# A change to a kernel

A Trainium2 kernel in raw Bass. Each change is traced through the code before it is run; then its result is given, and at the end why.

## The inputs

From the reference program:

~~~python
D_MODEL = 2048
BATCH = 1
SEQ = 256
DEPTH = 1
M_HEADS = 4
M_HEAD_DIM = 256
M_WIDTH = M_HEADS * M_HEAD_DIM
M_CHUNK = 64
M_CONV = 4
A_HEADS = 8
A_HEAD_DIM = 128
A_WIDTH = A_HEADS * A_HEAD_DIM
MOBA_BLOCK = 256
MOBA_TOPK = 3
Q_CHUNK = 16
REL_BUCKETS = 32
REL_MAX_DIST = 128
N_GROUPS = 4
EXP_PER_GROUP = 8
N_EXPERTS = N_GROUPS * EXP_PER_GROUP
TOP_K_IN_GROUP = 2
D_FF_EXPERT = 256
N_BRANCH = 2
RMS_EPS = 1e-6
LN_EPS = 1e-5
IN_COLS = 4 * M_WIDTH + 2 * M_HEADS + 3 * A_WIDTH + N_BRANCH * D_MODEL
kernel_name = 'hybrid_mlstm_moba_hmoe'
_drawn_inputs = setup_inputs
def setup_inputs(seed: int = 0) -> dict:
    key = jax.random.key(seed)
    ks = jax.random.split(key, 20)
    f32 = jnp.float32
    def nrm(k, shape, scale):
        return jax.random.normal(k, shape, f32) * scale
    i_bias = nrm(ks[4], (DEPTH, M_HEADS), 0.1)
    f_bias = jnp.linspace(3.0, 6.0, M_HEADS, dtype=f32)[None, :] + nrm(ks[5], (DEPTH, M_HEADS), 0.1)
    return {
        'x': nrm(ks[0], (BATCH, SEQ, D_MODEL), 1.0),
        'norm1_g': 1.0 + nrm(ks[1], (DEPTH, D_MODEL), 0.02),
        'w_in': nrm(ks[2], (DEPTH, D_MODEL, IN_COLS), D_MODEL ** -0.5),
        'conv_w': nrm(ks[3], (DEPTH, M_CONV, 2 * M_WIDTH), M_CONV ** -0.5),
        'if_bias': jnp.concatenate([i_bias, f_bias], axis=-1),
        'mnorm_g': 1.0 + nrm(ks[6], (DEPTH, M_WIDTH), 0.02),
        'w_branch_m': nrm(ks[7], (DEPTH, M_WIDTH, D_MODEL), M_WIDTH ** -0.5),
        'w_branch_a': nrm(ks[8], (DEPTH, A_WIDTH, D_MODEL), A_WIDTH ** -0.5),
        'w_out': nrm(ks[9], (DEPTH, D_MODEL, D_MODEL), D_MODEL ** -0.5),
        'rel_bias': nrm(ks[10], (REL_BUCKETS, A_HEADS), 0.5),
        'norm2_g': 1.0 + nrm(ks[11], (DEPTH, D_MODEL), 0.02),
        'w_grp': nrm(ks[12], (DEPTH, D_MODEL, N_GROUPS), D_MODEL ** -0.5),
        'b_grp': nrm(ks[13], (DEPTH, N_GROUPS), 0.01),
        'w_exp': nrm(ks[14], (DEPTH, D_MODEL, N_EXPERTS), D_MODEL ** -0.5),
        'b_exp': nrm(ks[15], (DEPTH, N_EXPERTS), 0.01),
        'w1': nrm(ks[16], (DEPTH, N_EXPERTS, D_MODEL, D_FF_EXPERT), D_MODEL ** -0.5),
        'w3': nrm(ks[17], (DEPTH, N_EXPERTS, D_MODEL, D_FF_EXPERT), D_MODEL ** -0.5),
        'w2': nrm(ks[18], (DEPTH, N_EXPERTS, D_FF_EXPERT, D_MODEL), D_FF_EXPERT ** -0.5),
        'final_g': 1.0 + nrm(ks[19], (D_MODEL,), 0.02),
    }
def setup_inputs(seed=0):
    import zlib
    import numpy as np
    out = dict(_drawn_inputs(seed))
    spreads = {}
    factors = {'mnorm_g': 3.285, 'b_grp': 4.928, 'b_exp': 11.581, 'final_g': 8.509, 'norm2_g': 2.76}
    for name, (base, spread) in spreads.items():
        noise = np.random.default_rng([zlib.crc32(name.encode()), seed]).standard_normal(out[name].shape)
        drawn = base * np.exp(spread * noise) if base else spread * noise
        out[name] = __import__('jax').numpy.asarray(drawn.astype(out[name].dtype))
    for name, factor in factors.items():
        out[name] = (out[name] * factor).astype(out[name].dtype)
    return out
~~~

## The kernel

This version passes the check below. Parts that the changes do not touch are left out, as marked.

~~~python
from contextlib import ExitStack, contextmanager
import numpy as np
import concourse.bass as bass
from concourse import mybir
F32 = mybir.dt.float32
F32R = mybir.dt.float32r
I32 = mybir.dt.int32
ALU = mybir.AluOpType
ACT = mybir.ActivationFunctionType
AX = mybir.AxisListType
ds = bass.ds
P = 128
T = 256
TT = T // P
D = 2048
DC = D // P
# ... lines 17 to 24 left out
FF = 256
FC = FF // P
# ... lines 27 to 34 left out
HALF_K = DC // 2
# ... lines 36 to 53 left out
SLOTS = 64
PAIRS = 2 * T
CHUNKS = T // SLOTS
GROUPS_OUT = TT * D // 512
REV = 384
G1_ROW, CONV_ROW, MN_ROW = 0, DC, DC + CONV * DC
G2_ROW = MN_ROW + M_WIDTH // P
PARAM_ROWS = G2_ROW + DC
# ... lines 62 to 72 left out
class Steps:
    def __init__(self, eng, sem):
        self.eng, self.sem, self.n, self.loops = eng, sem, 0, []
    def done(self, ins):
        ins.then_inc(self.sem, 1)
# ... lines 78 to 81 left out
        self.eng.wait_ge(self.sem, value)
# ... lines 83 to 92 left out
def layer(nc, x, norm1_g, w_in, conv_w, if_bias, mnorm_g, w_branch_m, w_branch_a, w_out, rel_bias,
          norm2_g, w_grp, b_grp, w_exp, b_exp, w1, w3, w2, final_g, onehot, out):
    ctx = ExitStack()
    with ctx:
        place = {"at": 2048, "end": 229 * 1000}
        def sb(name, shape, dt=F32, at=None):
            size = int(np.prod(shape[1:])) * 4
            where = place["at"] if at is None else at
            if at is None:
                place["at"] += (size + 31) // 32 * 32
            assert where + size <= place["end"], (name, where + size)
            return nc.alloc_sbuf_tensor_at(name, shape, dt, offset=where)
        def sem(name):
            return ctx.enter_context(nc.semaphore(name))
        KB = 1024
        AT_TOK = place["at"]
        AT_ACT = AT_TOK + 24 * KB
        AT_WRAW = AT_ACT + 32 * KB
        AT_WSPLIT = AT_WRAW + 32 * KB
        AT_GATES = AT_WSPLIT + 32 * KB
        AT_QK = AT_GATES + 32 * KB
        AT_SMALL = AT_QK + 32 * KB
        place["at"] = AT_SMALL
        tok = sb("tok", [P, 3, TT, M_WIDTH], at=AT_TOK)
        act_split = sb("act_split", [P, DC, 2, T], F32R, at=AT_ACT)
        wraw = sb("wraw", [P, RAW, HALF_K, UNIT], at=AT_WRAW)
        wsplit = sb("wsplit", [P, 2, HALF_K, 2, UNIT], F32R, at=AT_WSPLIT)
        gates = sb("gates", [P, 2 * DC, T], at=AT_GATES)
        xin = sb("xin", [P, TT, D], at=AT_GATES)
        qk = sb("qk", [P, 32, T], at=AT_QK)
        br_split = sb("br_split", [P, DC, 2, T], F32R, at=AT_QK)
        x2 = sb("x2", [P, TT, D], at=AT_TOK)
        xg = sb("xg", [P, DC, PAIRS + SLOTS], at=AT_TOK + 16 * KB)
        w13 = [sb("w13_a", [P, 2, 2, HALF_K, FF], at=AT_GATES), sb("w13_b", [P, 2, 2, HALF_K, FF], at=AT_WRAW)]
        AT_W2 = (place["end"] - 16 * KB) // 32 * 32
        w2s = [[sb("w2_a0", [P, FC, D], at=AT_GATES + 32 * KB), sb("w2_b0", [P, FC, D], at=AT_WRAW + 32 * KB)],
               [sb("w2_a1", [P, FC, D], at=AT_W2), sb("w2_b1", [P, FC, D], at=AT_WRAW + 48 * KB)]]
        x2lo = sb("x2lo", [P, TT, D], F32R, at=AT_QK)
        x2hi = sb("x2hi", [P, TT, D], F32R, at=AT_QK + 16 * KB)
        fin = sb("fin", [P, TT, D], at=AT_TOK + 16 * KB)
        fin_g = sb("fin_g", [P, D], at=AT_TOK + 32 * KB)
# ... lines 134 to 137 left out
        before = sb("before", [P, P])
# ... lines 139 to 141 left out
        g2T = sb("g2T", [P, DC])
        stat = sb("stat", [P, 64])
        power = sb("power", [P, TT])
        AT_PHASE = place["at"]
# ... lines 146 to 167 left out
        AT_EARLY = AT_CONV + 20 * KB
        param_rows = sb("param_rows", [PARAM_ROWS, P], at=AT_EARLY)
        wif_raw = sb("wif_raw", [P, DC, 2 * M_HEADS], at=AT_EARLY + 512)
        wif = sb("wif", [P, DC, 2, 2 * M_HEADS], F32R, at=AT_EARLY + 1024)
# ... lines 172 to 175 left out
        pre = sb("pre", [P, 2, T + CONV - 1], at=AT_CONV + 8 * KB)
        conv = sb("conv", [P, 2, 2, T], at=AT_CONV + 11 * KB)
        csig = sb("csig", [P, 2, T], at=AT_CONV + 16 * KB)
        diag = sb("diag", [P, TT, P], at=AT_CONV + 18 * KB)
        bsum = sb("bsum", [P, 2, 2, T], at=AT_CONV + 4 * KB)
        osum = sb("osum", [P, TT, UNIT], at=AT_CONV + 8 * KB)
        sqs = sb("sqs", [P, TT, UNIT], at=AT_CONV + 10 * KB)
        x2u = sb("x2u", [P, 2, TT, UNIT], at=AT_CONV + 12 * KB)
        x2T = sb("x2T", [P, 2, 2, T], at=AT_CONV + 16 * KB)
        xsq = sb("xsq", [P, TT, D], at=AT_QK)
        place["at"] = AT_PHASE
        wrt = sb("wrt", [P, DC, GROUPS + EXPERTS])
# ... lines 188 to 192 left out
        iota_s = sb("iota_s", [P, PAIRS])
        iota_c = sb("iota_c", [P, CHUNKS, SLOTS])
        assert place["at"] - 3 * KB - 256 < AT_CONV, "what is written while w_out streams"
# ... lines 196 to 210 left out
        sel = sb("sel", [P, TT, PAIRS], F32R)
        rms_rep = sb("rms_rep", [P, TT, P])
        assert place["at"] <= AT_W2
        slot_rms = sb("slot_rms", [P, PAIRS + SLOTS], at=AT_PHASE)
        xe = sb("xe", [P, 2, DC, SLOTS], at=AT_QK + 16 * KB)
        ys_hi = sb("ys_hi", [P, D], F32R, at=AT_QK + 24 * KB)
        ys_lo = [sb("ys_lo_left", [P, D // 2], F32R, at=AT_TOK + 52 * KB),
                 sb("ys_lo_right", [P, D // 2], F32R, at=AT_SEL)]
        place["at"] = AT_SEL + 4 * KB
        hid = sb("hid", [P, P])
        sg = sb("sg", [P, P])
# ... lines 222 to 227 stand in the diff
        ps = ctx.enter_context(nc.psum_tensor("ps", [P, 8, 512], F32))
        rev_dram = nc.dram_tensor("rev_dram", (A_HEADS, REV), F32, kind="Internal").ap()
        x_loaded = [sem("x_loaded_0"), sem("x_loaded_1")]
        par_loaded, late_loaded = sem("par_loaded"), sem("late_params_loaded")
        ident_ready, consts = sem("ident_ready"), sem("consts_ready")
        raw_loaded = [sem(f"raw_loaded{i}") for i in range(RAW)]
        rounded, split, used, acc_free = sem("rounded"), sem("split"), sem("used"), sem("acc_free")
        dve_s, pool_s = sem("dve_step"), sem("pool_step")
        squares, normed, turned, hi_ready, bank_free = (sem(n) for n in (
            "squares", "normed", "turned", "hi_ready", "bank_free"))
        param_turned, param_ready, wif_hi, wif_ready = (sem(n) for n in (
            "param_turned", "param_ready", "wif_hi", "wif_ready"))
        rev_summed, rev_ready, rev_stored, flip_loaded = (sem(n) for n in (
            "rev_summed", "rev_ready", "rev_stored", "bias_loaded"))
        conv_ready, conv_sig, first_tap, silu_done = (sem(n) for n in (
            "conv_ready", "conv_sigmoid", "first_tap", "silu_done"))
        if_products, if_copied, if_summed, absf_ready, expf_ready, onef_ready, lnf_ready, ls_ready, cum_summed, aa_ready = (
 sem(n) for n in ("if_products", "if_copied", "if_summed", "absf_ready", "expf_ready", "onef_ready", "lnf_ready",
                             "ls_ready", "cum_summed", "aa_ready"))
        aa_turned, aaT_ready, aa_spread, negM_ready, negM_turned, negMT_ready, mt_ready, expm_ready = (
            sem(n) for n in ("aa_turned", "aaT_ready", "aa_spread", "negM_ready", "negM_turned",
                             "negMT_ready", "mt_ready", "expm_ready"))
        o_ready, staged = sem("o_sigmoid_ready"), sem("staged")
        logits, scores, decay_arg, decay_exp = (sem(n) for n in (
            "logits_summed", "scores_summed", "decay_arg", "decay_exp"))
        negmax, prob_exp, prob_ready, scored_ready = (sem(n) for n in (
            "negmax_ready", "prob_exp", "prob_ready", "scored_ready"))
        prob_turned, num_summed, probT_ready, hm_ready, ha_summed, hm_turned, br_hi, br_lo = (
            sem(n) for n in ("prob_turned", "num_summed", "probT_ready", "hm_ready", "ha_summed",
                             "hm_turned", "branch_hi", "branch_lo"))
        root_go, root_done, gate_sig, y_sum, y_hi, y_ready = (sem(n) for n in (
            "root_go", "root_done", "gate_sigmoid", "y_sum", "y_hi", "y_ready"))
        x2_loaded, x2_ready, moe_par, iotas = (sem(n) for n in (
            "x2_loaded", "x2_ready", "expert_params_loaded", "iotas_ready"))
        squares2, x2_turned, x2T_ready, routed, wrt_ready = (sem(n) for n in (
            "squares2", "x2_turned", "x2T_ready", "router_summed", "router_weights_ready"))
        x2hi_ready, x2lo_ready = sem("x2hi_ready"), sem("x2lo_ready")
        gexp_go, gexp_done, mk_ready, rank_summed, sel_ready, xg_summed, xg_act, xg_dve, tab_ready = (
            sem(n) for n in ("group_exp_go", "group_exp_done", "chosen_ready", "rank_summed",
                             "selection_ready", "gathered", "gathered_even", "gathered_odd",
                             "table_ready"))
        w13_loaded = [[sem(f"w13{b}_{kh}_loaded") for kh in ("upper", "lower")] for b in "ab"]
        w2_loaded = [[sem(f"w2_loaded{slot}_{side}") for side in ("left", "right")] for slot in range(2)]
        xe_ready, h_summed, sg_ready, hid_ready, hid_turned, hidT_ready, y_summed, ys_ready = (
# ... lines 272 to 277 stand in the diff
            "final_g_loaded", "squares3", "squares_total", "out_stored", "x2g_ready"))
        out_ready = [sem("out_ready_0"), sem("out_ready_1")]
        dve_x = sem("dve_expert_step")
        win_v = w_in.rearrange("(h k p) n -> p h k n", h=2, p=P)
        wout_v = w_out.rearrange("(h k p) n -> p h k n", h=2, p=P)
        wbm_v = w_branch_m.rearrange("(k p) n -> p k n", p=P)
        wba_v = w_branch_a.rearrange("(k p) n -> p k n", p=P)
        x_v = x.rearrange("(t p) d -> p t d", p=P)
        out_v = out.rearrange("(t p) d -> p t d", p=P)
        w1_v = w1.rearrange("e (p c) f -> p e c f", c=DC)
        w3_v = w3.rearrange("e (p c) f -> p e c f", c=DC)
        w2_v = w2.rearrange("e (j p) n -> p e j n", p=P)
        def group_place(g):
            return g % 4 // 2, g // 4 * 2 + g % 2
# ... lines 292 to 297 stand in the diff
            with eng.If(most < SLOTS + 1):
                experts(1)
            with eng.Else():
                experts(CHUNKS)
            eng.end_ifs()
        @contextmanager
        def passes(eng, chunks, steps=None, per=0):
            if chunks == 1:
                yield 0
            elif steps is None:
                with eng.Fori(0, chunks) as c:
                    yield c
            else:
                with steps.loop(0, chunks, per) as c:
# ... lines 312 to 314 left out
        def _(sp):
            for t in range(TT):
                sp.dma_start(xin[:, t], x_v[:, t]).then_inc(x_loaded[t], 16)
            def load(slot, src, half):
                if half is not None:
                    sp.wait_ge(split, half + (1 - RAW))
                sp.dma_start(wraw[:, slot], src).then_inc(raw_loaded[slot], 16)
            def pair(col, half):
                for q in range(PAIR_HALVES):
                    load(q, win_v[:, q % 2, :, ds(col + (q // 2) * UNIT, UNIT)],
                         None if half is None else half + q)
            def pairs(start, units, col, unit):
                with sp.Fori(start, units // 2) as i:
                    pair(i * (2 * UNIT) + col, i * PAIR_HALVES + 2 * unit)
            pair(COL_QK, None)
            sp.dma_start(wif_raw[:], w_in[:, COL_IF:COL_QA].rearrange("(k p) n -> p k n", p=P)).then_inc(late_loaded, 16)
            sp.dma_start(ifb[:], if_bias.partition_broadcast(P)).then_inc(late_loaded, 16)
            sp.dma_start(relb[:], rel_bias).then_inc(late_loaded, 16)
            sp.dma_start(onehot_s[:], onehot).then_inc(late_loaded, 16)
            sp.dma_start(g2T[:], norm2_g.rearrange("(p c) -> p c", c=DC)).then_inc(late_loaded, 16)
            pairs(1, UNITS_QK, COL_QK, 0)
            sp.wait_ge(rev_ready, 1)
            sp.dma_start(rev_dram, rev[:]).then_inc(rev_stored, 16)
            sp.wait_ge(rev_stored, 16)
            for h in range(A_HEADS):
                sp.dma_start(bias_at[:, h], bass.AP(tensor=rev_dram.tensor, offset=h * REV + 1,
# ... lines 341 to 345 left out
            with sp.Fori(0, UNITS_BRANCH // 2) as i:
# ... lines 347 to 349 left out
            sp.wait_ge(br_lo, M_HEADS + 1)
            sp.dma_start(x2[:], x_v).then_inc(x2_loaded, 16)
            for q in range(PAIR_HALVES):
                load(q, wout_v[:, q // 2, :, (q % 2) * UNIT:(q % 2 + 1) * UNIT], 2 * UNIT_OUT + q)
            with sp.Fori(1, UNITS_OUT // 2) as i:
# ... lines 355 to 357 left out
            def load_hidden(b, e, kh):
                ks = slice(kh * HALF_K, (kh + 1) * HALF_K)
                for w, w_v in enumerate((w1_v, w3_v)):
                    sp.dma_start(w13[b][:, kh, w], w_v[:, e, ks]).then_inc(w13_loaded[b][kh], 16)
            def load_rows(slot, e_of, experts=(0, 1)):
                for h in range(2):
                    cols = slice(h * (D // 2), (h + 1) * (D // 2))
                    for b in experts:
                        sp.dma_start(w2s[slot][b][:, :, cols],
                                     w2_v[:, e_of(b), :, cols]).then_inc(w2_loaded[slot][h], 16)
            sp.wait_ge(y_ready, UNITS_BRANCH + 1)
            for kh in range(2):
                load_hidden(0, 0, kh)
            for kh in range(2):
                sp.wait_ge(split, HALVES + 2 * kh - 2)
                load_hidden(1, 1, kh)
            sp.wait_ge(used, HALVES - 1)
            load_rows(0, lambda b: b, (1,))
            sp.wait_ge(used, HALVES)
            load_rows(1, lambda b: b + 2, (1,))
# ... lines 378 to 393 stand in the diff
                        next_hidden(i)
                        sp.wait_ge(y_summed, i * (2 * chunks) + 1)
                        load_rows(slot, lambda b: ds(i * 2 + (b + 2), 1))
                sp.wait_ge(xe_ready, EXPERTS * chunks)
                sp.dma_start(fin_g[:], final_g.partition_broadcast(P)).then_inc(fing_loaded, 16)
            by_most(sp, experts)
            for h in range(2):
                for t in range(TT):
                    cols = slice(h * (D // 2), (h + 1) * (D // 2))
                    sp.wait_ge(out_ready[t], h + 1)
                    sp.dma_start(out_v[:, t, cols], fin[:, t, cols]).then_inc(out_stored, 16)
            sp.wait_ge(out_stored, 16 * 2 * TT)
        @block.gpsimd
        def _(pool):
            steps = Steps(pool, pool_s)
            for primed in (silu_done, hm_turned, ha_summed, br_lo, y_sum, y_ready, x2_ready, h_summed,
                           mix_turned, hid_turned, hid_ready, hidT_ready, slots_ready, y_summed, ys_ready, scattered, added):
# ... lines 411 to 427 left out
            def root(col, n, turn):
                pool.wait_ge(root_go, turn)
# ... lines 430 to 447 left out
            pool.iota(iota_e[:], pattern=[[1, EXPERTS]], base=-SLOTS, channel_multiplier=0,
                      allow_small_or_imprecise_dtypes=True)
            pool.iota(iota_s[:], pattern=[[1, PAIRS]], base=0, channel_multiplier=0,
                      allow_small_or_imprecise_dtypes=True)
            pool.iota(iota_c[:], pattern=[[SLOTS, CHUNKS], [1, SLOTS]], base=0,
# ... lines 453 to 456 left out
        def _(act):
# ... lines 458 to 463 left out
            def round_half(q, turn, half):
                act.wait_ge(raw_loaded[q % RAW], turn)
                if half is not None:
                    act.wait_ge(used, half - 1)
                act.activation(wsplit[:, q % 2, :, 0], wraw[:, q % RAW], ACT.Copy).then_inc(rounded, 1)
# ... lines 469 to 472 left out
            for g in range(DC // 2):
                if g % (DC // 4) == 0:
                    round_half(g // (DC // 4), 16, None)
                    act.wait_ge(param_ready, 1)
                act.wait_ge(turned, g + 1)
                for c in range(2):
                    act.activation(act_split[:, 2 * g + c, 0], ps[:, g, c * T:(c + 1) * T], ACT.Copy,
                                   scale=params[:, G1_ROW + 2 * g + c:G1_ROW + 2 * g + c + 1]).then_inc(hi_ready, 1)
# ... lines 481 to 486 left out
            def conv_pair(i):
                for u in range(2):
# ... lines 489 to 495 left out
                    for b in range(2):
                        last = act.activation(conv[:, u, b], pre[:, b, 0:T], ACT.Copy,
                                              scale=params[:, ds(i * 4 + (CONV_ROW + 2 * u + b), 1)])
# ... lines 499 to 502 left out
            act.activation(wif[:, :, 0], wif_raw[:], ACT.Copy).then_inc(wif_hi, 1)
# ... lines 504 to 510 left out
            act.activation(lsg[:], lsg[:], ACT.Exp, scale=-1.0).then_inc(expf_ready, 1)
# ... lines 512 to 523 left out
            act.activation(expm[:], expm[:], ACT.Exp, scale=-1.0).then_inc(expm_ready, 1)
            round_one(UNIT_VA, 5, UNITS_VA // 2 - 1)
            with act.Fori(0, M_HEADS) as i:
# ... lines 527 to 542 left out
                for a in range(2):
                    act.wait_ge(ha_summed, i * 2 + (a + 2))
                    act.activation(br_split[:, ds(i * 2 + (8 + a), 1), 0], ps[:, 4 + a, 0:T], ACT.Copy).then_inc(br_hi, 1)
                act.wait_ge(hm_turned, i + 2)
                for c in range(2):
                    act.activation(br_split[:, ds(i * 2 + c, 1), 0], ps[:, 6, c * T:(c + 1) * T], ACT.Copy,
                                   scale=params[:, ds(i * 2 + (MN_ROW + c), 1)]).then_inc(br_hi, 1)
# ... lines 550 to 556 left out
            def y_round(n):
                act.wait_ge(y_sum, n + 2)
                act.activation(act_split[:, ds(n * 2, 2), 0], bsum[:, 0], ACT.Copy).then_inc(y_hi, 1)
# ... lines 560 to 573 left out
            def x2T_copy(u, n):
                act.wait_ge(x2_turned, n + 1)
                act.activation(x2T[:, u], ps[:, u], ACT.Copy).then_inc(x2T_ready, 1)
            def out_unit(i, u, end=False):
# ... lines 578 to 588 left out
                act.activation(x2[:, :, cols], x2u[:, u], ACT.Copy)
                act.activation(x2hi[:, :, cols], x2u[:, u], ACT.Copy).then_inc(x2hi_ready, 1)
# ... lines 591 to 601 left out
                    out_unit(i, u)
            out_unit(UNITS_OUT // 2 - 1, 0, end=True)
            out_unit(UNITS_OUT // 2 - 1, 1, end=True)
            act.wait_ge(gexp_go, 1)
            for t in range(TT):
                last = act.activation(rt[:, 4, t, 0:GROUPS], lr[:, t, 0:GROUPS], ACT.Exp, bias=sc[:, 1, t:t + 1],
                                      accum_out=sc[:, 2, t:t + 1])
            last.then_inc(gexp_done, 1)
            act.wait_ge(gexp_go, 2)
            act.activation(sc[:, 6], sc[:, 5], ACT.Exp).then_inc(gexp_done, 1)
            for n, c in enumerate(gathers):
# ... lines 613 to 621 stand in the diff
                        s = i * chunks + c
                        act.activation(spare[:], ident[:, 0:1], ACT.Sigmoid)
                        for b in range(2):
                            n = s * 2 + b
                            act.wait_ge(h_summed, n + 2)
                            act.wait_ge(hid_ready, n + 1)
                            act.activation(sg[:], ps[:, 0, 0:P], ACT.Sigmoid).then_inc(sg_ready, 1)
                            act.wait_ge(hid_turned, n + 2)
                            act.wait_ge(y_summed, s * 2 + 1)
                            act.activation(hidT[:, b], ps[:, 1, 0:P], ACT.Copy).then_inc(hidT_ready, 1)
                        act.wait_ge(scattered, s * GROUPS_OUT + 1)
                        act.wait_ge(slots_ready, s + 2)
                        for h in range(2):
                            act.wait_ge(y_summed, s * 2 + (h + 2))
                            act.activation(ys_hi[:, h * (D // 2):(h + 1) * (D // 2)],
                                           ps[:, 2 + 2 * h:4 + 2 * h].rearrange("p a n -> p (a n)"),
                                           ACT.Copy, scale=slot_w[:, 0:1]).then_inc(ys_rounded, 1)
                for g in range(GROUPS_OUT):
                    t, n = group_place(g)
                    act.wait_ge(added, (EXPERTS // 2 * chunks - 1) * GROUPS_OUT + g + 2)
# ... lines 642 to 644 left out
            by_most(act, experts)
# ... lines 646 to 648 left out
            for h in range(2):
                cols = slice(h * (D // 2), (h + 1) * (D // 2))
                act.activation(fin[:, 0, cols], x2g[:, 0, cols], ACT.Copy, scale=stat[:, 42:43]).then_inc(out_ready[0], 1)
        @block.tensor
        def _(pe):
# ... lines 654 to 662 left out
            for g in range(DC // 2):
# ... lines 664 to 669 left out
            def channel_half(banks, q, first, last_half):
                w = wsplit[:, q % 2]
                for b in range(2):
                    for k in range(HALF_K):
                        a = act_of(q, k)
                        pe.matmul(banks[b], w[:, k, 0, b * P:(b + 1) * P], a, start=first and k == 0,
                                  stop=False)
                        last = pe.matmul(banks[b][:, 0:T], w[:, k, 1, b * P:(b + 1) * P], a[:, 0],
                                         start=False, stop=last_half and k == HALF_K - 1)
                last.then_inc(used, 1)
            def act_of(q, k):
                return act_split[:, (q % 2) * HALF_K + k]
            def token_half_in_place(banks, q, first, last_half):
                w = wsplit[:, q % 2]
                for t in range(TT):
                    for k in range(HALF_K):
                        a = act_of(q, k)
                        hi, lo = (a[:, part, t * P:(t + 1) * P] for part in range(2))
                        pe.matmul(banks[t][:, 0:UNIT], hi, w[:, k, 0], start=first and k == 0, stop=False)
                        pe.matmul(banks[t][:, 0:UNIT], hi, w[:, k, 1], start=False, stop=False)
                        last = pe.matmul(banks[t][:, 0:UNIT], lo, w[:, k, 0], start=False,
                                         stop=last_half and k == HALF_K - 1)
                last.then_inc(used, 1)
            def token_half(banks, q, first, last_half, rows_half=None):
                rows_half = q % 2 if rows_half is None else rows_half
                w = wsplit[:, q % 2]
                for t in range(TT):
                    for k in range(HALF_K):
                        a = act_of(rows_half, k)
                        pe.matmul(banks[t], a[:, 0, t * P:(t + 1) * P], w[:, k], start=first and k == 0,
                                  stop=False)
                        last = pe.matmul(banks[t][:, 0:UNIT], a[:, 1, t * P:(t + 1) * P], w[:, k, 0],
                                         start=False, stop=last_half and k == HALF_K - 1)
                last.then_inc(used, 1)
            def half(kind, q, half_no, unit_no, bank=0):
                pe.wait_ge(split, half_no + 1)
                if q % 2 == 0 and unit_no is not None:
# ... lines 707 to 715 left out
            for q in range(PAIR_HALVES):
                pe.wait_ge(bank_free, min(DC, (q + 1) * HALF_K))
# ... lines 718 to 723 left out
            for k in range(DC):
                last = pe.matmul(ps[0:4 * M_HEADS, 4], wif[:, k].rearrange("p a n -> p (a n)"),
                                 act_split[:, k].rearrange("p a t -> p (a t)"), start=k == 0, stop=k == DC - 1)
# ... lines 727 to 755 left out
            with pe.Fori(0, M_HEADS) as i:
# ... lines 757 to 780 left out
                for t, parts in enumerate(([(0, 0)], [(1, 0), (2, 1)])):
                    for n, (c, s) in enumerate(parts):
# ... lines 783 to 800 left out
            with pe.Fori(0, UNITS_BRANCH // 2) as i:
                for q in range(PAIR_HALVES):
# ... lines 803 to 806 left out
                    for b in range(2):
                        bank = ps[:, 4 * (1 - q // 2) + 2 * (q % 2) + b]
                        for k in range(HALF_K):
                            a = br_split[:, (q % 2) * HALF_K + k]
                            pe.matmul(bank, w[:, k, 0, b * P:(b + 1) * P], a, start=k == 0, stop=False)
                            last = pe.matmul(bank[:, 0:T], w[:, k, 1, b * P:(b + 1) * P], a[:, 0],
                                             start=False, stop=k == HALF_K - 1)
# ... lines 814 to 850 left out
            out_pair(UNITS_OUT // 2 - 1, end=True)
            route(UNITS_OUT // 2 - 1, 0)
            turn_x2(1, UNITS_OUT - 1)
            route(UNITS_OUT // 2 - 1, 1).then_inc(routed, 1)
            pe.wait_ge(mk_ready, 1)
            pe.matmul(ps[:, 1, 0:EXPERTS], before_r[:], mk[:, 0], start=True, stop=True)
            pe.matmul(ps[:, 1, EXPERTS:2 * EXPERTS], ones_r[:], mk[:, 0], start=True, stop=False)
            pe.matmul(ps[:, 1, EXPERTS:2 * EXPERTS], before_r[:], mk[:, 1], start=False, stop=True)
            for t in range(TT):
                last = pe.matmul(ps[:, 1, 2 * EXPERTS:3 * EXPERTS], ones_r[:], mk[:, t], start=t == 0, stop=t == TT - 1)
            last.then_inc(rank_summed, 1)
# ... lines 862 to 878 stand in the diff
                for k in range(DC):
                    if k % HALF_K == 0:
                        pe.wait_ge(w13_loaded[b][k // HALF_K], i * 32 + 32)
                    for f in range(FC):
                        last = pe.matmul(
                            ps[f * SLOTS:(f + 1) * SLOTS, 0, 0:2 * P].rearrange("p (w f) -> p w f", w=2),
                            xe[:, b, k], w13[b][:, k // HALF_K, :, k % HALF_K, f * P:(f + 1) * P],
                            start=k == 0, stop=k == DC - 1)
                    if k == HALF_K - 1:
                        last.then_inc(upper_used, 1)
                last.then_inc(h_summed, 1)
            def turn(s, b):
                pe.wait_ge(hidT_ready, s * 2 + (b + 1))
                if b == 0:
                    pe.wait_ge(slots_ready, s + 1)
                if b == 1:
                    pe.wait_ge(mix_ready, s + 1)
                    for t in range(TT):
                        last = pe.transpose(ps[:, 1, P + t * P:P + (t + 1) * P], mix[:, t], ident[:])
                    last.then_inc(mix_turned, 1)
                pe.wait_ge(hid_ready, s * 2 + (b + 2))
                pe.transpose(ps[:, 1, 0:P], hid[:], ident[:]).then_inc(hid_turned, 1)
            def rows(load_no, s, slot):
                pe.wait_ge(hidT_ready, s * 2 + 3)
                pe.wait_ge(ys_ready, s * 2 + 1)
                for n in range(4):
                    if n % 2 == 0:
                        pe.wait_ge(w2_loaded[slot][n // 2], load_no * 32 + 32)
                    for f in range(FC):
                        for b in range(2):
                            last = pe.matmul(ps[b * SLOTS:(b + 1) * SLOTS, 2 + n],
                                             hidT[:, b, f * SLOTS:(f + 1) * SLOTS],
                                             w2s[slot][b][:, f, n * 512:(n + 1) * 512],
                                             start=f == 0, stop=f == FC - 1)
                    if n % 2 == 1:
                        last.then_inc(y_summed, 1)
            def scatter(s, groups):
                for g in groups:
                    if g % 4 == 0:
                        pe.wait_ge(ys_ready, s * 2 + (g // 4 + 2))
                        pe.wait_ge(slots_ready, s + 2)
                    pe.wait_ge(added, s * GROUPS_OUT + max(1, g))
                    t, n = group_place(g)
                    to_tokens = slot_of[:, t * P:(t + 1) * P]
                    pe.matmul(ps[:, 6 + g % 2], to_tokens, ys_hi[:, n * 512:(n + 1) * 512], start=True, stop=False)
                    pe.matmul(ps[:, 6 + g % 2], to_tokens, ys_lo[n // 2][:, n % 2 * 512:(n % 2 + 1) * 512],
# ... lines 925 to 930 stand in the diff
                            with pe.Fori(0, chunks) as c:
                                s = i * chunks + c
                                for b in range(2):
                                    hidden(i, s, b)
                                    turn(s, b)
# ... lines 936 to 944 stand in the diff
                    scatter(i - 1, (0, 1, 2))
                    turn(i, 0)
                    hidden(i, i, 1)
                    scatter(i - 1, (3, 4, 5))
                    turn(i, 1)
                    scatter(i - 1, (6, 7))
                    rows(load_no, i, slot)
                with pe.Fori(0, EXPERTS // 4 - 1) as j:
                    pair(j * 2 + 1, j, 1)
                    pair(j * 2 + 2, j + 1, 0)
                pair(EXPERTS // 2 - 1, EXPERTS // 4 - 1, 1)
                scatter(EXPERTS // 2 - 1, range(GROUPS_OUT))
            by_most(pe, experts)
        @block.vector
        def _(dve):
# ... lines 960 to 966 left out
            def sum_halves(outs, banks):
                for o, bank in zip(outs, banks):
                    last = dve.tensor_reduce(o, halves_sum(bank), AX.X, ALU.add)
                last.then_inc(acc_free, 1)
            def rms(col, out_col, n, turn):
                dve.tensor_scalar(stat[:, out_col:out_col + n], stat[:, col:col + n], 1.0 / D, RMS_EPS,
                                  ALU.mult, ALU.add).then_inc(root_go, 1)
                dve.wait_ge(root_done, turn)
# ... lines 975 to 987 left out
            for c in range(DC):
                if c % HALF_K == 0:
                    split_half(c // HALF_K, c // HALF_K)
# ... lines 991 to 998 left out
            def conv_pair(i, steps):
                for u in range(2):
# ... lines 1001 to 1012 left out
                    for j in range(1, CONV):
                        for b in range(2):
                            tap = params[:, ds(i * 4 + (CONV_ROW + j * DC + 2 * u + b), 1)]
# ... lines 1016 to 1210 left out
            dve.tensor_tensor(wrt[:], wrt[:], params[:, G2_ROW:].unsqueeze(2).to_broadcast([P, DC, n_r]),
# ... lines 1212 to 1303 left out
            for t in range(TT):
                dve.tensor_scalar(rms_rep[:, t], ones[:], stat[:, 22 + t:23 + t], None, ALU.mult)
# ... lines 1306 to 1316 left out
            for t in range(TT):
                last = dve.tensor_scalar(sel[:, t], iota_s[:], stat[:, 44 + t:45 + t], None, ALU.is_equal)
            steps.done(last)
            for t in range(TT):
                last = dve.scalar_tensor_tensor(sel[:, t], iota_s[:], stat[:, 46 + t:47 + t], sel[:, t].bitcast(F32),
# ... lines 1322 to 1324 left out
            steps.done(dve.tensor_scalar(sc[:, W_1], sc[:, E_EXP], 1.0, None, ALU.add))
            steps.done(dve.tensor_tensor(sc[:, W_1], sc[:, W_1], sc[:, GSUM], ALU.mult))
            steps.done(dve.reciprocal(sc[:, W_1], sc[:, W_1]))
            steps.done(dve.tensor_tensor(sc[:, W_2], sc[:, W_1], sc[:, E_EXP], ALU.mult))
            steps.done(dve.tensor_tensor(wt[:], oh[:, :, 0], by_token(W_1, EXPERTS), ALU.mult))
            steps.done(dve.tensor_tensor(rt[:, 3], oh[:, :, 1], by_token(W_2, EXPERTS), ALU.mult))
            dve.tensor_tensor(wt[:], wt[:], rt[:, 3], ALU.add)
            dve.tensor_reduce(stat[:, 35:36], table[:, 0], AX.X, ALU.max)
            for c in range(CHUNKS):
                last = dve.tensor_scalar(starts[:, :, c], table[:, 1], float(c * SLOTS), float(PAIRS), ALU.add, ALU.min)
            steps.done(last)
            dve.tensor_copy(starts_i[:], starts[0:1])
# ... lines 1337 to 1359 stand in the diff
                        last = dve.tensor_scalar(mix[:, t, b * SLOTS:(b + 1) * SLOTS],
                                                 iota_c[:, ds(c, 1)].rearrange("p c s -> p (c s)"),
                                                 rank[:, t, ds(i * 2 + b, 1)], wt[:, t, ds(i * 2 + b, 1)],
                                                 ALU.is_equal, ALU.mult)
                last.then_inc(mix_ready, 1)
            def silu(s, b):
                dve.wait_ge(sg_ready, s * 2 + (b + 1))
                dve.wait_ge(hid_turned, s * 2 + (b + 1))
                steps_x.done(dve.tensor_tensor(hid[:], sg[:], ps[:, 0, 0:P], ALU.mult))
                dve.tensor_tensor(hid[:], hid[:], ps[:, 0, P:2 * P], ALU.mult).then_inc(hid_ready, 1)
            def slots(s):
                dve.wait_ge(mix_turned, s + 2)
# ... lines 1372 to 1376 left out
                for h in range(2):
                    dve.wait_ge(ys_rounded, s * 2 + (h + 1))
                    dve.scalar_tensor_tensor(ys_lo[h][:], ps[:, 2 + 2 * h:4 + 2 * h].rearrange("p a n -> p (a n)"),
                                             slot_w[:, 0:1], ys_hi[:, h * (D // 2):(h + 1) * (D // 2)].bitcast(F32),
                                             ALU.mult, ALU.subtract).then_inc(ys_ready, 1)
            def add(s, groups):
                for g in groups:
                    dve.wait_ge(scattered, s * GROUPS_OUT + (g + 2))
                    dve.wait_ge(added, s * GROUPS_OUT + 1)
                    t, n = group_place(g)
                    cols = x2[:, t, n * 512:(n + 1) * 512]
                    dve.tensor_tensor(cols, cols, ps[:, 6 + g % 2], ALU.add).then_inc(added, 1)
# ... lines 1389 to 1395 stand in the diff
                            tokens_in(i, c, s)
                            for b in range(2):
                                silu(s, b)
                            slots(s)
# ... lines 1400 to 1406 stand in the diff
                    with steps_x.loop(1, EXPERTS // 2, 2) as i:
                        tokens_in(i, 0, i)
                        ys_split(i - 1)
                        silu(i, 0)
                        add(i - 1, (0, 1, 2))
                        silu(i, 1)
                        add(i - 1, (3, 4, 5, 6, 7))
                        slots(i)
                    ys_split(EXPERTS // 2 - 1)
                    for g in range(GROUPS_OUT):
                        add(EXPERTS // 2 - 1, (g,))
                        if g > 0:
                            gained(chunks, g - 1)
                if chunks > 1:
                    for g in range(GROUPS_OUT - 1):
                        gained(chunks, g)
                gained(chunks, GROUPS_OUT - 1)
            def gained(chunks, g):
                if g == 0:
                    dve.wait_ge(fing_loaded, 16)
                dve.wait_ge(added, (EXPERTS // 2 * chunks - 1) * GROUPS_OUT + g + 2)
# ... lines 1428 to 1430 left out
            by_most(dve, experts)
# ... lines 1432 to 1458 left out
~~~

## The check

Each version is built for the chip and then run in the instruction-level simulator with its race detector on. The run must end, and the outputs must be finite and agree with the reference within bounds. A version can fail by a data race, a semaphore race, a deadlock, NaN or inf, wrong values, a read of memory that it has not written, or a refusal by the build. The simulator fills memory that was never written with NaN and refuses most reads of bytes that still belong to an earlier tile.

## Change 1, to the kernel above

~~~diff
--- before.py
+++ after.py
@@ -222,6 +222,7 @@
         spare = sb("spare", [P, 1])
         slot_w = sb("slot_w", [P, 1])
         mix = sb("mix", [P, TT, P])
+        xe_first = sb("xe_first", [P, DC, SLOTS], at=AT_TOK + 52 * KB)
         assert place["at"] <= AT_W2
         slot_of = sb("slot_of", [P, T], F32R, at=AT_ONES_R)
         hidT = sb("hidT", [P, 2, P], at=AT_IOTA_S)
@@ -272,6 +273,8 @@
             sem(n) for n in ("xe_ready", "hidden_summed", "hidden_sigmoid", "hid_ready", "hid_turned",
                              "hidT_ready", "ye_summed", "ye_ready"))
         upper_used = sem("upper_chunks_used")
+        first_rms_summed, first_rms_ready, first_xe = (sem(n) for n in (
+            "first_rms_summed", "first_rms_ready", "first_xe_ready"))
         mix_ready, mix_turned, slots_ready, scattered, added, ys_rounded = (sem(n) for n in (
             "mix_ready", "mix_turned", "slots_ready", "scattered", "added", "ye_rounded"))
         fing_loaded, squares3, squares_total, out_stored, x2g_ready = (sem(n) for n in (
@@ -292,6 +295,9 @@
         def halves_sum(bank):
             return bank.rearrange("p (a n) -> p n a", a=2)
         gathers = [*range(12), None, *range(12, DC)]
+        GATHER_BANKS, COMMON_GATHERS, BEHIND = 6, 3, 3
+        def gather_bank(n):
+            return ps[:, 2 + n % GATHER_BANKS]
         def by_most(eng, experts):
             eng.wait_ge(tab_ready, 1)
             most = eng.value_load(most_i[0:1, 0:1], min_val=0, max_val=T)
@@ -378,16 +384,29 @@
             sp.wait_ge(routed, 1)
             sp.wait_ge(x2lo_ready, UNITS_OUT)
             load_rows(1, lambda b: b + 2, (0,))
-            sp.wait_ge(xg_summed, DC + 1)
-            load_rows(0, lambda b: b, (0,))
             def experts(chunks):
+                def upper(i, b):
+                    sp.wait_ge(upper_used, i * (2 * chunks) + (2 * chunks - 1 + b))
+                    load_hidden(b, ds(i * 2 + (b + 2), 1), 0)
+                def lower(i, b):
+                    sp.wait_ge(h_summed, i * (2 * chunks) + (2 * chunks + b))
+                    load_hidden(b, ds(i * 2 + (b + 2), 1), 1)
                 def next_hidden(i):
                     for b in range(2):
-                        sp.wait_ge(upper_used, i * (2 * chunks) + (2 * chunks - 1 + b))
-                        load_hidden(b, ds(i * 2 + (b + 2), 1), 0)
-                        sp.wait_ge(h_summed, i * (2 * chunks) + (2 * chunks + b))
-                        load_hidden(b, ds(i * 2 + (b + 2), 1), 1)
-                next_hidden(0)
+                        upper(i, b)
+                        lower(i, b)
+                def last_rows_of_first():
+                    sp.wait_ge(xg_summed, DC + 1)
+                    load_rows(0, lambda b: b, (0,))
+                if chunks == 1:
+                    upper(0, 0)
+                    last_rows_of_first()
+                    lower(0, 0)
+                    upper(0, 1)
+                    lower(0, 1)
+                else:
+                    last_rows_of_first()
+                    next_hidden(0)
                 with sp.Fori(0, EXPERTS // 4 - 1) as j:
                     for slot in range(2):
                         i = j * 2 + (slot + 1)
@@ -613,9 +632,9 @@
                 if n % 2 == 0:
                     act.wait_ge(xg_summed, n + 1)
                     if c is None:
-                        act.activation(slot_rms[:, 0:PAIRS], ps[:, n % 8], ACT.Copy).then_inc(xg_act, 1)
+                        act.activation(slot_rms[:, SLOTS:PAIRS], gather_bank(n)[:, SLOTS:], ACT.Copy).then_inc(xg_act, 1)
                     else:
-                        act.activation(xg[:, c, 0:PAIRS], ps[:, n % 8], ACT.Copy, scale=g2T[:, c:c + 1]).then_inc(xg_act, 1)
+                        act.activation(xg[:, c, 0:PAIRS], gather_bank(n), ACT.Copy, scale=g2T[:, c:c + 1]).then_inc(xg_act, 1)
             def experts(chunks):
                 with act.Fori(0, EXPERTS // 2) as i:
                     with passes(act, chunks) as c:
@@ -862,17 +881,51 @@
             pe.wait_ge(sel_ready, 1)
             pe.wait_ge(x2lo_ready, UNITS_OUT)
             parts = [part[:].rearrange("p t (q c) -> p t c q", c=DC) for part in (x2hi, x2lo)]
-            for n, c in enumerate(gathers):
-                if n >= 8:
-                    pe.wait_ge((xg_act, xg_dve)[n % 2], (n - 8) // 2 + 1)
+            for t in range(TT):
+                last = pe.matmul(ps[:, 1, 0:SLOTS], rms_rep[:, t], sel[:, t, 0:SLOTS].bitcast(F32), start=t == 0,
+                                 stop=t == TT - 1)
+            last.then_inc(first_rms_summed, 1)
+            def gather(n, first_read):
+                c = gathers[n]
+                if n >= GATHER_BANKS:
+                    before_n = n - GATHER_BANKS
+                    pe.wait_ge((xg_act, xg_dve)[n % 2], before_n // 2 + 1)
+                    if first_read and gathers[before_n] is not None:
+                        pe.wait_ge(first_xe, gathers[before_n] + 1)
                 for t in range(TT):
                     if c is None:
-                        last = pe.matmul(ps[:, n % 8], rms_rep[:, t], sel[:, t].bitcast(F32), start=t == 0, stop=t == TT - 1)
+                        last = pe.matmul(gather_bank(n), rms_rep[:, t], sel[:, t].bitcast(F32), start=t == 0, stop=t == TT - 1)
                         continue
                     for k, part in enumerate(parts):
-                        last = pe.matmul(ps[:, n % 8], part[:, t, c], sel[:, t], start=t == 0 and k == 0,
+                        last = pe.matmul(gather_bank(n), part[:, t, c], sel[:, t], start=t == 0 and k == 0,
                                          stop=t == TT - 1 and k == 1)
                 last.then_inc(xg_summed, 1)
+            for n in range(COMMON_GATHERS):
+                gather(n, False)
+            def first_hidden(k):
+                if k == 0:
+                    pe.wait_ge(hid_ready, 1)
+                if k % HALF_K == 0:
+                    pe.wait_ge(w13_loaded[0][k // HALF_K], 32)
+                pe.wait_ge(first_xe, k + 1)
+                for f in range(FC):
+                    last = pe.matmul(
+                        ps[f * SLOTS:(f + 1) * SLOTS, 0, 0:2 * P].rearrange("p (w f) -> p w f", w=2),
+                        xe_first[:, k], w13[0][:, k // HALF_K, :, k % HALF_K, f * P:(f + 1) * P],
+                        start=k == 0, stop=k == DC - 1)
+                if k == HALF_K - 1:
+                    last.then_inc(upper_used, 1)
+                if k == DC - 1:
+                    last.then_inc(h_summed, 1)
+            def gather_with_first_hidden():
+                done = 0
+                for n in range(COMMON_GATHERS, DC + 1):
+                    gather(n, True)
+                    if gathers[n] is not None and gathers[n] >= BEHIND:
+                        first_hidden(done)
+                        done += 1
+                for k in range(done, DC):
+                    first_hidden(k)
             def hidden(i, s, b):
                 pe.wait_ge(xe_ready, s * 2 + (b + 1))
                 pe.wait_ge(hid_ready, s * 2 + (b + 1))
@@ -925,6 +978,8 @@
                               start=False, stop=True).then_inc(scattered, 1)
             def experts(chunks):
                 if chunks > 1:
+                    for n in range(COMMON_GATHERS, DC + 1):
+                        gather(n, False)
                     with pe.Fori(0, EXPERTS // 4) as j:
                         for slot in range(2):
                             i = j * 2 + slot
@@ -936,9 +991,10 @@
                                 rows(j, s, slot)
                                 scatter(s, range(GROUPS_OUT))
                     return
-                for b in range(2):
-                    hidden(0, 0, b)
-                    turn(0, b)
+                gather_with_first_hidden()
+                turn(0, 0)
+                hidden(0, 0, 1)
+                turn(0, 1)
                 rows(0, 0, 0)
                 def pair(i, load_no, slot):
                     hidden(i, i, 0)
@@ -1337,23 +1393,30 @@
             dve.tensor_copy(most_i[:], stat[0:1, 35:36]).then_inc(tab_ready, 1)
             dve.memset(xg[:, :, PAIRS:], 0.0)
             dve.memset(slot_rms[:, PAIRS:], 0.0)
-            def gathered():
+            def gathered(first):
+                dve.wait_ge(first_rms_summed, 1)
+                dve.tensor_copy(slot_rms[:, 0:SLOTS], ps[:, 1, 0:SLOTS]).then_inc(first_rms_ready, 1)
+                dve.wait_ge(first_rms_ready, 1)
                 for n, c in enumerate(gathers):
+                    dve.wait_ge(xg_summed, n + 1)
+                    if first and c is not None:
+                        dve.scalar_tensor_tensor(xe_first[:, c], gather_bank(n)[:, 0:SLOTS], g2T[:, c:c + 1],
+                                                 slot_rms[:, 0:SLOTS], ALU.mult, ALU.mult).then_inc(first_xe, 1)
                     if n % 2 == 1:
-                        dve.wait_ge(xg_summed, n + 1)
-                        dve.tensor_scalar(xg[:, c, 0:PAIRS], ps[:, n % 8], g2T[:, c:c + 1], None, ALU.mult).then_inc(xg_dve, 1)
+                        dve.tensor_scalar(xg[:, c, 0:PAIRS], gather_bank(n), g2T[:, c:c + 1], None, ALU.mult).then_inc(xg_dve, 1)
                 dve.wait_ge(xg_act, DC // 2 + 1)
                 dve.wait_ge(xg_dve, DC // 2)
             steps_x = Steps(dve, dve_x)
-            def tokens_in(i, c, s, before_copies=None):
+            def tokens_in(i, c, s, experts=(0, 1)):
                 starts_at = [dve.value_load(starts_i[0:1, ds(i * 2 + b, 1), ds(c, 1)], min_val=0, max_val=PAIRS)
-                             for b in range(2)]
-                if before_copies:
-                    before_copies()
+                             for b in experts]
+                if len(experts) == 1:
+                    gathered(True)
                 dve.wait_ge(h_summed, s * 2 + 1)
-                for b, at in enumerate(starts_at):
+                for b, at in zip(experts, starts_at):
                     factors = slot_rms[:, ds(at, SLOTS)].unsqueeze(1).to_broadcast([P, DC, SLOTS])
-                    dve.tensor_tensor(xe[:, b], xg[:, :, ds(at, SLOTS)], factors, ALU.mult).then_inc(xe_ready, 1)
+                    dve.tensor_tensor(xe[:, b], xg[:, :, ds(at, SLOTS)], factors,
+                                      ALU.mult).then_inc(xe_ready, 3 - len(experts))
                 dve.wait_ge(mix_turned, s + 1)
                 for b in range(2):
                     for t in range(TT):
@@ -1389,7 +1452,7 @@
             def experts(chunks):
                 steps_x.n = 0
                 if chunks > 1:
-                    gathered()
+                    gathered(False)
                     with steps_x.loop(0, EXPERTS // 2, 2 * chunks) as i:
                         with steps_x.loop(0, chunks, 2) as c:
                             s = i * chunks + c
@@ -1400,7 +1463,7 @@
                             ys_split(s)
                             add(s, range(GROUPS_OUT))
                 else:
-                    tokens_in(0, 0, 0, before_copies=gathered)
+                    tokens_in(0, 0, 0, (1,))
                     for b in range(2):
                         silu(0, b)
                     slots(0)
~~~

### Trace

1. The hunks in order.
 - `xe_first` [P,16,64], 4 KB at AT_TOK+52 KB.
 - Three semaphores: `first_rms_summed`, `first_rms_ready`, `first_xe`.
 - `gather_bank(n)` is bank 2+n%6, formerly n%8.
 - SP: for one chunk, `upper(0, 0)` goes ahead of the last w2 rows.
 - ACT: `slot_rms[:, SLOTS:PAIRS]` only, and the new banks.
 - PE: first rms product in bank 1, `gather`, `first_hidden` in bank 0, and both `experts` paths.
 - DVE: `gathered(first)` also writes `xe_first`; `tokens_in` takes `experts`; `xe_ready` rises by `3 - len(experts)`.

2. Space. `xg` takes 16·576·4 = 36 KB from AT_TOK+16 KB and ends at +52 KB. `xe_first` covers +52 to +56 KB, and `wraw` starts at +56 KB. It shares bytes with the tail of `act_split` and with `ys_lo_left`. DVE writes it after `xg_summed`, which follows the w_out products on the in-order PE. `ys_lo_left` is written after `ys_rounded`, which needs `rows`, behind `first_hidden(15)`. The placement closes.

3. Are the first rms values written before they are used? PE waits `sel_ready` and writes ps[:,1,0:64] from two fp32 products, then `first_rms_summed` becomes 1. DVE copies 64 columns and waits `first_rms_ready` 1 before any `scalar_tensor_tensor` reads them. ACT later writes columns 64 to 511, which are disjoint, and the tail comes from the memset. Bank 1 held the rank sums; the choice of slots is made before `sel_ready`, though the exact lines are left out. The next write of bank 1 is in `turn(0, 0)`, after `hid_ready` 2, which DVE gives later than its copy.

4. Gather counts.
 - n=0..2 use banks 2..4 and n=3..5 use 5..7.
 - n=6 reuses bank 2 and waits `xg_act` 1 and `first_xe` 1.
 - n=12, the rms gather, waits `xg_act` 4 and `first_xe` 7.
 - n=16 reuses the bank of n=10, waiting `xg_act` 6 and `first_xe` 11.
 Both readers are waited for before PE overwrites a bank. Bank 4 of n=2 is reused by n=8, which waits `xg_act` 2 and `first_xe` 3. Reuse by PE is sound.

5. Could `first_hidden` hang? After gather c=3 it takes k=0 and waits `first_xe` 1. At c=15 it takes k=12, and 13 to 15 follow the loop, so all sixteen run. DVE adds to `first_xe` as soon as each gather lands and needs no hidden product. k=0 and k=8 wait 32 on the two halves of w13_a; SP reloads the upper half only at `upper_used` 1, after k=7. `lower(0, 0)` waits `h_summed` 2, which is the primed 1 plus k=15. `upper(0, 1)` waits `upper_used` 2, from `hidden(0, 0, 1)`. No cycle.

6. w2_a0 begins at AT_GATES+32 KB = AT_QK, over `x2lo`. `last_rows_of_first` still waits `xg_summed` 17, every gather. SP can be held at `upper(0, 0)` until k=7, but PE reaches k=7 without these rows. The delay is harmless.

7. Is `xe` ready by count? `tokens_in(0, 0, 0, (1,))` fills only `xe[:, 1]` and adds 2. `hidden(0, 0, 1)` waits 2; expert pair 1 then waits 3 and 4; SP's last wait is 32 = 2 + 30. The region covers x2hi, and the DVE waits on `xg_act` 9 and `xg_dve` 8 prove all gathers finished. The Trainium skill's overview says compute semaphores go up by 1; whether the builder objects to 2 is not shown, and that remains a small doubt.

8. Values. Expert 0's exclusive start is slot 0, assuming the left-out table lines give that prefix. `xe_first` is gather × g2T × rms, the same product as `xg` × `slot_rms`. Bank 0 starts each half at k=0 and stops at k=15; the two f outputs lie in partitions 0–63 and 64–127, so their zero regions are separate. Interleaved gathers are in other banks. `k == 0` waits the primed `hid_ready`.

9. `turn(0, 0)` before `hidden(0, 0, 1)`: it waits `hid_ready` 2, from `silu(0, 0)`, which needs `sg_ready` 1 from ACT after `h_summed` 2. DVE gets there after writing `xe[:, 1]` and mix. The chain runs. With several chunks, PE does gathers 3 to 16 without `first_xe` waits, matching `gathered(False)`, which never adds to it.

10. Who reads a gather bank, and when? Previously even n was read by ACT alone and odd n by DVE alone. Now, for even n with a channel, ACT does `act.wait_ge(xg_summed, n + 1)` and then `act.activation(xg[:, c, 0:PAIRS], gather_bank(n), ...)`. DVE does `dve.wait_ge(xg_summed, n + 1)` and then reads `gather_bank(n)[:, 0:SLOTS]` into `xe_first`. Take n=4, c=4, bank 6: both waits are met by the same increment to 5. Is there another wait between the readers? DVE has none on `xg_act` until the loop ends, and ACT has none on `first_xe`. For n=0, bank 2, DVE may come later because of the rms copy, but nothing orders it. n=16, bank 6, repeats the pattern. n=12 is read by ACT only. Eight banksful are therefore read by both engines over all four quadrants.

11. Does read against read matter? The Trainium skill's PSUM page says it does: ScalarE and VectorE reading one bank × quadrant at once raise `PSUM_COLLISION` and mostly get wrong data, and the guard must be by bank. The kernel elsewhere keeps such an order: `ys_split` waits `ys_rounded`, and `silu` waits `sg_ready`, before reading a bank ACT read. This place has no such line. Whether the detector treats two reads as a conflict is not shown; if it checks only bytes with a write among them, the change runs clean.

12. Weighing: space, counts, slot reuse, values and progress all close. The increment by 2 is a slight doubt. The one opening is the unordered ACT and DVE reads of banks 2 to 7 for even n, reachable on the ordinary schedule. The forecast is a PSUM bank conflict, with real uncertainty about how reads are judged.

Verdict before the run: it fails with a data race (chance of passing: 45 in 100).

### Result

The version failed with a data race.

~~~text
PsumBankConflict: PSUM bank conflict (core 0): DVE READ(ps) and the earlier Activation READ(ps) both use PSUM bank 2, partitions 0-31, and nothing orders them: the earlier instruction is Activation instruction #268 and engine DVE is only synchronized with Activation instructions through #267.
Prior Instruction I-1569 : ACT Activation wait:S[gathered]>=1 out=[dt.float32@xg_58_set:[[9216, 128], [1, 512]]] in=[dt.float32@ps_set+1024:[[4096, 128], [1, 512]], 0, dt.float32@g2T_77_set:[[16, 128], [1, 1]], 0] func=ActivationFunctionType.Copy  update:S[gathered_even]++1
Current Instruction I-6476 : DVE TensorScalarPtr wait:S[gathered]>=1 out=[dt.float32@xe_first_150_set:[[1024, 128], [1, 64]]] in=[dt.float32@ps_set+1024:[[4096, 128], [1, 64]], dt.float32@g2T_77_set:[[16, 128], [1, 1]], dt.float32@slot_rms_140_set:[[576, 128], [1, 64]]] op0=AluOpType.mult reverse0=False op1=AluOpType.mult reverse1=False apply_transpose=False is_tensor_scalar_addr=False is_scalar_tensor_tensor=True is_tensor_tensor_scan=False negate_second_output=False  update:S[first_xe_ready]++1
~~~

## Trying a fix

Steps 10 and 11 found this fault. The message shows its first case, n=0: Activation #268, the `xg` copy from bank 2, and the DVE `xe_first` read both wait only for `gathered` 1. DVE is synchronized through #267, so one reader must wait for the other.

~~~diff
--- before.py
+++ after.py
@@ -1401,4 +1401,6 @@
                     dve.wait_ge(xg_summed, n + 1)
                     if first and c is not None:
+                        if n % 2 == 0:
+                            dve.wait_ge(xg_act, n // 2 + 1)
                         dve.scalar_tensor_tensor(xe_first[:, c], gather_bank(n)[:, 0:SLOTS], g2T[:, c:c + 1],
                                                  slot_rms[:, 0:SLOTS], ALU.mult, ALU.mult).then_inc(first_xe, 1)
~~~

For each even channel gather, DVE now waits for `xg_act` at n // 2 + 1, ACT's own increment; n=12 is included in that count, so n=16 needs 9. ACT waits for nothing from `first_xe`, and PE already waits for both readers before reuse, so no cycle appears. Odd gathers have DVE as sole reader. The main risk is a second fault hidden by the first, such as the increment by 2 or a left-out overlap. Chance of passing: 86 in 100.

The patched version passed the check.

The run confirms that the fault is gone and that `xe_ready` raised by 2 passes this check; the patched version was not run on a chip. It cures the fault. DVE now waits for ACT's own copy before it reads each shared bank, so those two reads can no longer overlap; DVE's later reads, odd gathers included, stand behind the same wait. The printed lines show no further place to mend.

## Why change 1 failed

The deciding rule is in the message and the Trainium skill's PSUM page: two engines on one bank and quadrant must be ordered, reads included.

Before the change each gather bank had a single reader, ACT for even n and DVE for odd, and PE waited on that reader's `xg_act` or `xg_dve` before reuse. The new `first_xe` wait in `gather` extends that guard to the second reader, but it too covers only reuse.

A chip would be harmed when the reads overlap, as is likely because one increment can release both. The kernel was not run on one.

The trace in hindsight. Step 10 decided it, and its count of eight shared gathers holds (nine even n, less n=12), as does bank 6 for n=4 and n=16. Step 12 is false in one detail: it puts the unordered reads in banks 2 to 7, but `2 + n % 6` with even n gives only banks 2, 4 and 6. Step 11's doubt, whether two reads count as a conflict, is settled by the message: yes. Step 7's doubt about raising `xe_ready` by 2 is settled for the build and simulator, since the patched version keeps it. Step 3 on the rank sums in bank 1 and step 8 on expert 0 starting at slot 0 rested on left-out lines; the patched version keeps both arrangements and passed.

To carry over. When a change gives a PSUM bank a second reader on another engine in the same quadrant, look for what orders the two reads, either a wait of one on the other or a chain of waits that leads from one to the other; a shared wait on the producer, or the producer waiting for both before reuse, does not order them.
